# A change to a kernel

A Trainium2 kernel in raw Bass. Each change is traced through the code before it is run; then its result is given, and at the end why.

## The inputs

From the reference program:

~~~python
D_MODEL = 1024
BATCH = 1
SEQ = 512
DEPTH = 1
DEC_BATCH = 8
DEC_SEQ = 1
PAST_LEN = 4096
PAGE_SIZE = 128
D_A = D_MODEL
H_A = 8
DK_A = D_A // H_A
DV_A = D_A // H_A
D_B = D_MODEL
P_B = 64
H_B = D_B // P_B
N_STATE = 128
G_B = 2
CONV_W = 4
D_CONV_A = 2 * D_A
D_CONV_B = D_B + 2 * G_B * N_STATE
D_MIX = D_A + D_B
SPLIT_SIZES = (D_A, D_A, D_A, D_A, H_A, H_A, D_B, D_CONV_B, H_B)
D_PROJ = sum(SPLIT_SIZES)
CHUNK = 128
PEER_HEADS = 8
N_KEYS = 128
N_EXPERTS = N_KEYS * N_KEYS
D_KEY = 256
PEER_TOPK = 16
PEER_BLOCK = 256
EPS = 1e-6
kernel_name = 'hymba_mlstm_ssd_peer_step'
~~~

The reference program's inputs, by name, type and shape:

~~~text
x_prompt: float32 [1, 512, 1024]
x_sample: float32 [8, 1, 1024]
c_prompt: float32 [1, 1024]
c_sample: float32 [8, 1024]
state_mlstm_c: float32 [1, 8, 8, 128, 128]
state_mlstm_n: float32 [1, 8, 8, 128]
state_mlstm_m: float32 [1, 8, 8]
state_mlstm_conv: float32 [1, 8, 3, 2048]
state_ssm: float32 [1, 8, 16, 64, 128]
state_ssm_conv: float32 [1, 8, 3, 1536]
w_ada: float32 [1, 1024, 6144]
b_ada: float32 [1, 6144]
norm1_g: float32 [1, 1024]
norm2_g: float32 [1, 1024]
w_in: float32 [1, 1024, 6688]
mlstm_gate_b: float32 [1, 2, 8]
conv_a_w: float32 [1, 4, 2048]
conv_a_b: float32 [1, 2048]
mlstm_norm_g: float32 [1, 1024]
conv_b_w: float32 [1, 4, 1536]
conv_b_b: float32 [1, 1536]
dt_bias: float32 [1, 16]
a_log: float32 [1, 16]
d_skip: float32 [1, 16]
ssm_norm_g: float32 [1, 1024]
w_out: float32 [1, 2048, 1024]
peer_w_query: float32 [1, 1024, 2048]
peer_sub_keys: float32 [1, 2, 128, 128]
peer_u: float32 [1, 16384, 1024]
peer_v: float32 [1, 16384, 1024]
final_norm_g: float32 [1024]
~~~

## The kernel

This version passes the check below. Parts that the changes do not touch are left out, as marked.

~~~python
from contextlib import ExitStack
import concourse.bass as bass
from concourse import mybir
F32 = mybir.dt.float32
F32R = mybir.dt.float32r
BF16 = mybir.dt.bfloat16
U32 = mybir.dt.uint32
ALU = mybir.AluOpType
ACT = mybir.ActivationFunctionType
AX_X = mybir.AxisListType.X
P = 128
D = 1024
KD = D // P
T = 512
B = 8
N = T + B
HN = N // 2
L = 128
NC = T // L
H_A = 8
H_B = 16
# ... lines 22 to 24 left out
NQ, NK, NV, NO, NZ, NX = 0, 8, 16, 24, 32, 40
SLOTS = 52
IG0, Z0, DT0 = 4096, 4112, 6672
# ... lines 28 to 33 left out
KSCALE = float(P) ** -0.5
V_BADA, V_N1, V_N2, V_CAW = 0, 48, 56, 64
V_CAB, V_CBW, V_CBB, V_GA, V_GB, V_GF = 128, 144, 192, 204, 212, 220
NVEC = 228
class Chain:
    def __init__(self, engine, sem):
        self.engine, self.sem, self.n = engine, sem, 0
    def __call__(self, instruction):
        self.n += 1
        instruction.then_inc(self.sem, 1)
        self.engine.wait_ge(self.sem, self.n)
# ... lines 45 to 51 left out
    def sem(self, name):
        self.semaphores.append(self.nc.alloc_semaphore(name=name))
        return self.semaphores[-1]
# ... lines 55 to 57 left out
        self.nc.all_engine_barrier()
def halves(t):
    return t.rearrange("p (a n) -> p a n", a=2)
def setup_phase(nc, A, S):
# ... lines 62 to 67 stand in the diff
        zeroed, consts, turned, moved, moved_c = sem("zeroed"), sem("consts"), sem("turned"), sem("moved"), sem("moved_c")
        pool_own = sem("pool_own_set")
        loads = [
            (0, 0, A["b_ada"][0].rearrange("(r p) -> r p", p=P)),
# ... lines 72 to 90 left out
        block = ctx.enter_context(nc.Block())
        @block.sync
        def _(sp):
            for tile, at, src in loads:
                sp.dma_start(rows[at:at + src.shape[0], tile, :], src).then_inc(rows_in, 16)
# ... lines 96 to 99 left out
            for at, col, n in ((0, IG0, 8), (32, IG0 + 8, 8), (64, DT0, 16)):
                sp.dma_start(S.wg[:, :, at:at + n], wi[:, :, col:col + n]).then_inc(small_in, 16)
            for row, src in enumerate((A["mlstm_gate_b"][0, 0], A["mlstm_gate_b"][0, 1])):
                sp.dma_start(S.col[0:H_A, row:row + 1], src.rearrange("(a b) -> a b", b=1)).then_inc(small_in, 16)
            for row, name in ((2, "dt_bias"), (3, "a_log"), (4, "d_skip")):
                sp.dma_start(S.col[0:H_B, row:row + 1], A[name][0].rearrange("(a b) -> a b", b=1)).then_inc(small_in, 16)
# ... lines 106 to 108 left out
        def _(pool):
            own = Chain(pool, pool_own)
            own(nc.gpsimd.memset(S.ident[:, :], 0.0))
            nc.gpsimd.affine_select(out=S.ident[:, :], in_=S.ident[:, :], compare_op=ALU.not_equal, fill=1.0,
                                    base=0, pattern=[[-1, P]], channel_multiplier=1).then_inc(consts, 1)
            nc.gpsimd.iota(S.iota[:, :], [[1, P]], base=0, channel_multiplier=0,
                           allow_small_or_imprecise_dtypes=True)
            own(nc.gpsimd.memset(S.far[:, :], 0.0))
            own(nc.gpsimd.affine_select(out=S.far[:, :], in_=S.far[:, :], compare_op=ALU.is_ge, fill=FAR,
                                        base=0, pattern=[[1, P]], channel_multiplier=-1))
# ... lines 119 to 124 stand in the diff
            nc.vector.tensor_copy(S.vec[:, P:NVEC], ps[0][:, P:P + 100])
            nc.vector.tensor_copy(S.xT[:, :, T:N].rearrange("p k b -> p b k"),
                                  ps[0][:, 384:448].rearrange("p (b k) -> p b k", k=KD))
            nc.vector.tensor_copy(S.n0[:, :], ps[0][:, 448:512]).then_inc(moved, 1)
            nc.vector.tensor_copy(S.cbufa[:, 0:384], ps[1][:, 0:384])
            nc.vector.tensor_copy(S.cbufb[:, 0:128], ps[1][:, 384:512])
            nc.vector.tensor_copy(S.cbufb[:, 128:288], ps[2][:, 0:160]).then_inc(moved, 1)
# ... lines 132 to 143 stand in the diff
            pe.wait_ge(rows_in, 16 * len(loads))
            for t in range(10):
                h = height[t]
                mm = nc.tensor.transpose(ps[t // 4][:, t % 4 * P:t % 4 * P + h], rows[0:h, t, :], S.ident[0:h, 0:h])
# ... lines 148 to 150 left out
            for k in range(KD):
                if k >= 5:
                    pe.wait_ge(moved, 2 + k - 4)
                for t in range(NC):
                    mm = nc.tensor.transpose(ps[3 + k % 5][:, t * L:(t + 1) * L], xrow[:, t, k * P:(k + 1) * P], S.ident[:, :])
                mm.then_inc(turned, 1)
def project(nc, name, runs, w, K, X, width, evict):
    cols = 4096 // K
    per = cols // P
    wv = w.rearrange("(k p) n -> p k n", p=P)
    with Phase(nc) as ctx:
        wb = [ctx.enter_context(nc.sbuf_tensor(f"wb{i}_{name}", [P, K, cols], F32)) for i in range(2)]
        ps = [ctx.enter_context(nc.psum_tensor(f"ps{i}_{name}", [P, 2, 512], F32)) for i in range(2)]
        w_in = [ctx.sem(f"w_in{i}_{name}") for i in range(2)]
        product = ctx.sem(f"product_{name}")
        evicted = ctx.sem(f"evicted_{name}")
        block = ctx.enter_context(nc.Block())
        def over_runs(engine, step):
            pairs = 0
            for col, n, chunk in runs:
                with engine.Fori(0, n) as i:
                    for j in range(2):
                        step(i, pairs, j, col, chunk)
                pairs += n
        @block.sync
        def _(sp):
            def load(i, pairs, j, col, _):
                sp.wait_ge(product, 2 * per * i + per * (2 * pairs + j + 1))
                sp.dma_start(wb[j][:, :, :], wv[:, :, bass.ds(i * (2 * cols) + (col + j * cols), cols)]).then_inc(w_in[j], 16)
            over_runs(sp, load)
        @block.tensor
        def _(pe):
            pe.sem_inc(product, 2 * per)
            def multiply(i, pairs, j, *_):
                pe.wait_ge(w_in[j], 16 * i + 16 * (pairs + 1))
# ... lines 186 to 203 left out
def project_split(nc, name, runs, w, XH, XL, out):
    per = 2
    cols = per * P
    wv = w.rearrange("(k p) n -> p k n", p=P)
    with Phase(nc) as ctx:
        sb = lambda n, s, d=F32: ctx.enter_context(nc.sbuf_tensor(f"{n}_{name}", s, d))
        wb = [sb(f"wb{i}", [P, KD, cols]) for i in range(2)]
        wH = [sb(f"wH{i}", [P, KD, P], F32R) for i in range(2)]
        wL = [sb(f"wL{i}", [P, KD, P], F32R) for i in range(2)]
        ps = [ctx.enter_context(nc.psum_tensor(f"ps{i}_{name}", [P, 2, 512], F32)) for i in range(2)]
        w_in = [ctx.sem(f"w_in{i}_{name}") for i in range(2)]
        high, low, product, evicted = (ctx.sem(f"{n}_{name}") for n in ("high", "low", "product", "evicted"))
        block = ctx.enter_context(nc.Block())
        def over_runs(engine, step):
            pairs = 0
            for col, n, chunk in runs:
                with engine.Fori(0, n) as i:
                    for j in range(2):
                        step(i, pairs, j, col, chunk)
                pairs += n
        @block.sync
        def _(sp):
            def load(i, pairs, j, col, _):
                sp.wait_ge(low, 2 * per * i + per * (2 * pairs + j + 1))
                sp.dma_start(wb[j][:, :, :], wv[:, :, bass.ds(i * (2 * cols) + (col + j * cols), cols)]).then_inc(w_in[j], 16)
            over_runs(sp, load)
        @block.scalar
        def _(act):
            def move_high(i, pairs, j, *_):
                act.wait_ge(w_in[j], 16 * i + 16 * (pairs + 1))
                for m in range(per):
                    act.wait_ge(product, 2 * per * i + (2 * per * pairs + j * per + m + 1))
                    nc.scalar.activation(wH[m][:, :, :], wb[j][:, :, m * P:(m + 1) * P], ACT.Copy).then_inc(high, 1)
            over_runs(act, move_high)
        @block.gpsimd
        def _(pool):
            pool.sem_inc(low, 2 * per)
            def move_low(i, pairs, j, *_):
                for m in range(per):
                    pool.wait_ge(high, 2 * per * i + (2 * per * pairs + j * per + m + 1))
                    nc.gpsimd.tensor_tensor(wL[m][:, :, :], wb[j][:, :, m * P:(m + 1) * P], wH[m][:, :, :].bitcast(F32), ALU.subtract).then_inc(low, 1)
            over_runs(pool, move_low)
        @block.tensor
        def _(pe):
            pe.sem_inc(product, 2)
            def multiply(i, pairs, j, *_):
                for m in range(per):
                    c = 2 * per * pairs + j * per + m
                    pe.wait_ge(low, 2 * per * i + (c + 1 + 2 * per))
                    pe.wait_ge(evicted, 2 * per * i + (c + 1))
                    for h in range(2):
                        tok = slice(h * HN, (h + 1) * HN)
                        for k in range(KD):
                            for n, (a, b) in enumerate(((wH, XH), (wH, XL), (wL, XH))):
                                mm = nc.tensor.matmul(ps[m][:, h, 0:HN], a[m][:, k, :], b[:, k, tok],
                                                      start=(k == 0 and n == 0), stop=(k == KD - 1 and n == 2))
                    mm.then_inc(product, 1)
            over_runs(pe, multiply)
        @block.vector
        def _(dve):
            dve.sem_inc(evicted, 2)
            def move(i, pairs, j, _, chunk):
                for m in range(per):
                    c = j * per + m
                    dve.wait_ge(product, 2 * per * i + (2 * per * pairs + c + 1 + 2))
# ... lines 269 to 320 stand in the diff
        ps = ctx.enter_context(nc.psum_tensor(f"ps_{name}", [P, 2, 512], F32))
        squared, summed, scaled, rooted = (ctx.sem(f"{n}_{name}") for n in ("squared", "summed", "scaled", "rooted"))
        act_own = ctx.sem(f"act_own_{name}")
        dve_own = ctx.sem(f"dve_own_{name}")
        block = ctx.enter_context(nc.Block())
        @block.scalar
        def _(act):
# ... lines 328 to 334 left out
            nc.scalar.activation(S.rb[:, :], S.rb[:, :], ACT.Exp, scale=-0.5).then_inc(rooted, 1)
        @block.tensor
        def _(pe):
            for k in range(n_chunks):
                pe.wait_ge(squared, k + 1)
                for h in range(2):
                    mm = nc.tensor.matmul(ps[:, h, 0:HN], S.ones[:, :], sq[:, k % 2, h * HN:(h + 1) * HN],
                                          start=(k == 0), stop=(k == n_chunks - 1))
                mm.then_inc(summed, 1)
        @block.vector
        def _(dve):
            dve.wait_ge(summed, n_chunks)
            nc.vector.tensor_scalar(halves(S.rb[:, :]), ps[:, :, 0:HN], 1.0 / (n_chunks * P), EPS, ALU.mult, ALU.add).then_inc(scaled, 1)
            dve.wait_ge(rooted, 1)
            finish(dve, Chain(dve, dve_own))
# ... lines 350 to 362 left out
def gates_phase(nc, A, S, R, O):
    with Phase(nc) as ctx:
        sem = ctx.sem
        sb = lambda n, s: ctx.enter_context(nc.sbuf_tensor(n, s, F32))
# ... lines 367 to 383 left out
        acted, zeroed, dve_own, act_own, pool_own = sem("acted"), sem("zeroed_gate"), sem("dve_own_gate"), sem("act_own_gate"), sem("pool_own_gate")
        rowed, columned, expanded, spread, out_done = sem("rowed"), sem("columned"), sem("expanded"), sem("spread"), sem("gate_out")
        block = ctx.enter_context(nc.Block())
        @block.gpsimd
        def _(pool):
            own = Chain(pool, pool_own)
            own(nc.gpsimd.memset(pick[:, :, :], 0.0))
            for at in (0, 32):
                own(nc.gpsimd.affine_select(out=pick[:, :, :], in_=pick[:, :, :], compare_op=ALU.not_equal, fill=1.0,
                                            base=-at, pattern=[[-1, H_B], [0, P]], channel_multiplier=1))
            own(nc.gpsimd.tensor_copy(S.pick[:, :, :], pick[:, :, :]))
        @block.tensor
        def _(pe):
            pe.wait_ge(acted, 2)
            for q, r in enumerate((R.a, row["inter"], row["w"], row["em"], R.cum, R.dt, rw, re)):
                n = H_A if q < 4 else H_B
                for c in range(NC):
                    at = (c * 8 + q) * 16
# ... lines 402 to 427 left out
        def _(dve):
# ... lines 429 to 445 left out
            for c in range(NC):
                at = slice(c * L, (c + 1) * L)
# ... lines 448 to 450 left out
            for c in range(NC):
                at = slice(c * L, (c + 1) * L)
# ... lines 453 to 469 left out
            v.tensor_copy(S.mP[:, :], mc[:, NC:NC + 1]).then_inc(rowed, 2)
            dve.wait_ge(acted, 2)
            v.tensor_tensor(xa[:, :, :], bcast(va[:, :], 1, H_A), bcast(S.ident[0:H_A, 0:H_A], 2, 28), ALU.mult)
            v.tensor_tensor(xb[:, :, :], bcast(vb[:, :], 1, H_B), bcast(S.ident[0:H_B, 0:H_B], 2, 21), ALU.mult).then_inc(expanded, 1)
# ... lines 474 to 480 left out
            v.tensor_copy(S.ba[:, :, :].rearrange("p a b -> p (a b)"), pb[:, 0, 0:224])
            v.tensor_copy(S.bb[:, :, :].rearrange("p a b -> p (a b)"), pb[:, 1, 0:336]).then_inc(spread, 1)
        @block.sync
        def _(sp):
            sp.wait_ge(rowed, 2)
            sp.dma_start(O["p_m"][0, 0].rearrange("(h a) -> h a", a=1), S.mP[:, :]).then_inc(out_done, 16)
            sp.dma_start(O["s_m"][0].rearrange("b h -> h b"), S.mS[:, :], allow_slow_non_contiguous=True).then_inc(out_done, 16)
            sp.wait_ge(out_done, 32)
def conv_phase(nc, A, S, O):
    with Phase(nc) as ctx:
# ... lines 491 to 577 stand in the diff
            sp.wait_ge(out_done, 16 * 6)
def mlstm_phase(nc, S, R, O):
    with Phase(nc) as ctx:
        sem = ctx.sem
        sb = lambda n, s: ctx.enter_context(nc.sbuf_tensor(n, s, F32))
# ... lines 583 to 592 left out
        bank = lambda n: ctx.enter_context(nc.psum_tensor(n, [P, 512], F32))
# ... lines 594 to 597 left out
        ones_set, squared, centred, var_ready, rooted, normed, hturned, hmoved, dve_own, act_own, n_out, o_done = (
            sem(n + "_ml") for n in ("ones_set", "squared", "centred", "var_ready", "rooted", "normed", "hturned", "hmoved", "dve_own", "act_own", "n_out", "out_done"))
        block = ctx.enter_context(nc.Block())
        q, k, v = (lambda h, c, s=s: S.proj[:, s + h, c * L:(c + 1) * L] for s in (NQ, NK, NV))
        col = lambda c, quantity, h: S.cols[:, c, quantity, h:h + 1]
# ... lines 603 to 731 left out
        def _(sp):
            sp.wait_ge(c_ready, NC * H_A)
            sp.dma_start(O["p_c"][0, 0].rearrange("h d v -> d h v"), C[:, :, 0:P]).then_inc(o_done, 16)
            sp.wait_ge(n_out, 2)
            sp.dma_start(O["p_n"][0, 0], S.nrow[:, :]).then_inc(o_done, 16)
            sp.wait_ge(o_done, 32)
def ssd_phase(nc, S, R, O):
    with Phase(nc) as ctx:
        sem = ctx.sem
        sb = lambda n, s: ctx.enter_context(nc.sbuf_tensor(n, s, F32))
# ... lines 742 to 750 left out
        bank = lambda n: ctx.enter_context(nc.psum_tensor(n, [P, 512], F32))
        a, cb, py = ([bank(f"{n}{i}_ssd") for i in range(2)] for n in ("a", "cb", "py"))
# ... lines 753 to 756 left out
        block = ctx.enter_context(nc.Block())
        tok = lambda slot, c: S.proj[:, slot, c * L:(c + 1) * L]
        col = lambda c, quantity, h: S.cols[:, c, quantity, h:h + 1]
# ... lines 760 to 879 left out
        def _(sp):
            for g in range(G_B):
                sp.wait_ge(m["so_ready"], g + 1)
                sp.dma_start(O["p_ssm"][0, 0, HG * g:HG * (g + 1)].rearrange("(f a) p n -> (a p) f n", a=2), so[:, :, :]).then_inc(m["o_done"], 16)
            sp.wait_ge(m["o_done"], 16 * G_B)
# ... lines 885 to 888 left out
        sem = ctx.sem
        sb = lambda n, s: ctx.enter_context(nc.sbuf_tensor(n, s, F32))
# ... lines 891 to 898 left out
        nrow = sb("nrow_sm", [64, P])
# ... lines 900 to 905 left out
        block = ctx.enter_context(nc.Block())
# ... lines 907 to 993 left out
            V.tensor_tensor(brow[32:32 + B, :], ph[0:B, :], brow[0:B, :].bitcast(F32), ALU.subtract).then_inc(m["rows"], 1)
# ... lines 995 to 1074 left out
JG = 4
# ... lines 1076 to 1082 left out
        block = ctx.enter_context(nc.Block())
        @block.vector
        def _(dve):
            own = Chain(dve, own_s)
            for k in range(KD):
                nc.vector.scalar_tensor_tensor(out=S.xT[:, k, 0:T], in0=src[:, k, 0:T], scalar=S.mod[:, gate + k, 0:1],
                                               in1=S.xT[:, k, 0:T], op0=ALU.mult, op1=ALU.add)
            own(nc.vector.tensor_tensor(t[:, :, :], src[:, :, T:N], S.mod[:, gate:gate + KD, 1:9], ALU.mult))
            own(nc.vector.tensor_tensor(S.xT[:, :, T:N], S.xT[:, :, T:N], t[:, :, :], ALU.add))
def split_phase(nc, name, src, XH, XL, gates_of=None):
    S = gates_of
    with Phase(nc) as ctx:
        high, low, gated, moved = (ctx.sem(f"{n}_{name}") for n in ("high", "low", "gated", "moved"))
        ps = ctx.enter_context(nc.psum_tensor(f"ps_{name}", [P, 2, 512], F32))
        block = ctx.enter_context(nc.Block())
        @block.scalar
        def _(act):
            for k in range(KD):
                nc.scalar.activation(XH[:, k, :], src[:, k, :], ACT.Copy).then_inc(high, 1)
            if S:
                act.wait_ge(gated, 1)
                nc.scalar.activation(halves(S.gate[:, :]), ps[0:96, :, 0:HN], ACT.Copy).then_inc(moved, 1)
        @block.tensor
        def _(pe):
            if S:
                for h in range(2):
                    for k in range(KD):
                        mm = nc.tensor.matmul(ps[0:96, h, 0:HN], S.wg[:, k, :], src[:, k, h * HN:(h + 1) * HN],
                                              start=(k == 0), stop=(k == KD - 1))
                mm.then_inc(gated, 1)
        @block.vector
        def _(dve):
            for k in range(KD):
                dve.wait_ge(high, k + 1)
                nc.vector.tensor_tensor(XL[:, k, :], src[:, k, :], XH[:, k, :].bitcast(F32), ALU.subtract).then_inc(low, 1)
            dve.wait_ge(low, KD)
# ... lines 1119 to 1123 left out
        ps = [ctx.enter_context(nc.psum_tensor(f"ps_sc{i}", [P, 4, P], F32)) for i in range(4)]
        pk = ctx.enter_context(nc.psum_tensor("pk_sc", [P, 4, P], F32))
        keys_in, keys_t, keys_s, gathered, scored, kept = (ctx.sem(n + "_sc") for n in ("keys_in", "keys_t", "keys_s", "gathered", "scored", "kept"))
        block = ctx.enter_context(nc.Block())
        @block.sync
        def _(sp):
            sp.dma_start(keys[:, :, :], A["peer_sub_keys"][0].rearrange("j k d -> k j d")).then_inc(keys_in, 16)
            sp.wait_ge(keys_in, 16)
        @block.vector
        def _(dve):
            nc.vector.tensor_copy(qs[:, :, :, :].rearrange("p j h b -> p h j b"),
                                  qry[:, :, T:N].rearrange("p (h j) b -> p h j b", j=2)).then_inc(gathered, 1)
# ... lines 1136 to 1164 left out
    LINKS = 19
    def __init__(self, nc, S, name, ctx, rows, H, lists=None):
        sb = lambda n, s, d=F32: ctx.enter_context(nc.sbuf_tensor(f"{n}_{name}", s, d))
        self.nc, self.S, self.H, self.rows = nc, S, H, rows
# ... lines 1169 to 1181 left out
        self.sum = sb("sum", [rows, H])
    def best_of(self, own, half, values, work, top, idx, n):
        V = self.nc.vector
        at = slice(8 * half, 8 * half + 8)
        src = work if half else values
# ... lines 1187 to 1201 left out
        V, n, H = self.nc.vector, self.rows, self.H
# ... lines 1203 to 1224 left out
        V = self.nc.vector
# ... lines 1226 to 1228 left out
        V = self.nc.vector
# ... lines 1230 to 1233 left out
        V = self.nc.vector
# ... lines 1235 to 1242 left out
        self.engine, self.sem, self.i, self.links, self.n = engine, sem, i, links, 0
# ... lines 1244 to 1253 left out
        sb = lambda n, s, d=F32: ctx.enter_context(nc.sbuf_tensor(f"{n}_{name}", s, d))
        self.nc, self.S, self.base, self.pairs, self.bufs, self.dram = nc, S, base, pairs, bufs, hidden_dram
# ... lines 1256 to 1265 left out
        self.turned, self.high, self.low, self.hidden, self.gelued = (ctx.sem(f"{n}_{name}") for n in ("turned", "high", "low", "hidden", "gelued"))
    def load(self, sp, i, p):
        b, per = p % self.bufs, self.pairs // self.bufs
        sp.wait_ge(self.turned, 4 * self.pairs * i + 4 * (p + 1))
        sp.dma_start(self.u[b][:, :, :], self.uv[:, bass.ds(i * (2 * self.pairs) + 2 * (self.base + p), 2), :]).then_inc(self.u_in[b], 16)
# ... lines 1271 to 1273 left out
        p, b, per = u // 2, u // 2 % self.bufs, self.pairs // self.bufs
# ... lines 1275 to 1282 left out
        S = self.S
# ... lines 1284 to 1293 left out
    def move_high(self, act, i, u):
        for x in range(2):
            act.wait_ge(self.turned, 2 * self.units * i + (2 * u + x + 1 + 4 * self.bufs))
            if x == 0:
                act.wait_ge(self.hidden, 2 * self.units * i + (2 * u + 2))
            self.nc.scalar.activation(self.utH[u % 2][:, 4 * x:4 * x + 4, :], self.pt[x][:, :, :], ACT.Copy).then_inc(self.high, 1)
    def gelu(self, act, i, u):
        b, per = u // 2 % self.bufs, self.pairs // self.bufs
# ... lines 1302 to 1320 left out
    def move_low(self, dve, i, u):
        for x in range(2):
            dve.wait_ge(self.high, 2 * self.units * i + (2 * u + x + 1))
            self.nc.vector.tensor_tensor(self.utL[u % 2][:, 4 * x:4 * x + 4, :], self.pt[x][:, :, :],
                                         self.utH[u % 2][:, 4 * x:4 * x + 4, :].bitcast(F32), ALU.subtract).then_inc(self.low, 1)
def topk_phase(nc, A, S, hidden_dram):
    with Phase(nc) as ctx:
        H = Hidden(nc, A, S, "tk", ctx, 0, PAIRS_TK, 3, hidden_dram)
        K = TopK(nc, S, "tk", ctx, P, PH)
# ... lines 1330 to 1337 left out
        block = ctx.enter_context(nc.Block())
        U = H.units
# ... lines 1340 to 1399 left out
        def _(pool):
            with pool.Fori(0, NC) as i:
                pool.wait_ge(m["hit"], 1 * i + 1)
                for h in range(PH):
                    k = slice(h * TOPK, (h + 1) * TOPK)
                    last = nc.gpsimd.tensor_tensor(K.hit[:, k, :], K.hit[:, k, :], bcast(K.cidx[:, h, :], 1, TOPK), ALU.mult)
                last.then_inc(m["picked"], 1)
# ... lines 1407 to 1452 left out
def gate_matrix_phase(nc, A, S, gates, hidden_dram):
    QUADS = (0, 1, 2, 2, 2, 2, 2, 2)
# ... lines 1455 to 1457 left out
    with Phase(nc) as ctx:
        H = Hidden(nc, A, S, "gm", ctx, NC * PAIRS_TK, PAIRS_GM, 2, hidden_dram)
        sb = lambda n, s: ctx.enter_context(nc.sbuf_tensor(n, s, F32))
# ... lines 1461 to 1463 left out
        ps = [ctx.enter_context(nc.psum_tensor(f"ps_gm{i}", [P, 4, P], F32)) for i in range(BANKS)]
        picks, hot, multiplied, staged, stored = (ctx.sem(n + "_gm") for n in ("picks", "hot", "multiplied", "staged", "stored"))
        block = ctx.enter_context(nc.Block())
        gv = gates.rearrange("g i b e -> i b g e")
        U = H.units
        first = [sum(QUADS[:u]) for u in range(U + 1)]
        @block.sync
        def _(sp):
            with sp.Fori(0, NTB) as i:
                for p in range(PAIRS_GM):
                    H.load(sp, i, p)
# ... lines 1475 to 1541 left out
def value_phase(nc, A, S, gates, hidden_dram):
    with Phase(nc) as ctx:
        sem = ctx.sem
        sb = lambda n, s, d=F32: ctx.enter_context(nc.sbuf_tensor(n, s, d))
# ... lines 1546 to 1550 left out
        wH = [sb(f"wH{i}", [P, JG, N], F32R) for i in range(2)]
        wL = [sb(f"wL{i}", [P, JG, N], F32R) for i in range(2)]
        po = [ctx.enter_context(nc.psum_tensor(f"po_v{i}", [P, 2, 512], F32)) for i in range(4)]
        v_in, a_in, g_in = ([sem(f"{n}_in{i}_v") for i in range(2)] for n in "vag")
        high, low, weighted, w_high, w_low, mixed, added, zero = (
            sem(n + "_v") for n in ("high", "low", "weighted", "w_high", "w_low", "mixed", "added", "zero"))
        block = ctx.enter_context(nc.Block())
# ... lines 1558 to 1591 left out
        def _(dve):
# ... lines 1593 to 1604 left out
            def add(i, s, k):
# ... lines 1606 to 1620 left out
        def _(pe):
            pe.sem_inc(mixed, 2 * KD)
            with pe.Fori(0, NG // 2) as i:
                for s in range(2):
                    for kp in range(KD // 2):
                        pe.wait_ge(added, 2 * KD * i + (KD * s + 2 * kp + 2 + KD))
                        for j in range(JG):
# ... lines 1628 to 1630 left out
                            for x in range(2):
                                k = 2 * kp + x
                                cols = slice(k * P, (k + 1) * P)
                                for h in range(2):
                                    tok = slice(h * HN, (h + 1) * HN)
# ... lines 1636 to 1640 left out
def output_phase(nc, S, O, y):
    with Phase(nc) as ctx:
        st = [ctx.enter_context(nc.sbuf_tensor(f"st_out{i}", [P, 2, 512], F32)) for i in range(2)]
        ps = [ctx.enter_context(nc.psum_tensor(f"ps_out{i}", [P, 2, 512], F32)) for i in range(2)]
        turned, moved, done = (ctx.sem(n + "_out") for n in ("turned", "moved", "done"))
        block = ctx.enter_context(nc.Block())
# ... lines 1647 to 1656 left out
        def _(act):
            for t, (_, n, _) in enumerate(tiles):
                act.wait_ge(turned, t + 1)
                if t >= 2:
                    act.wait_ge(done, 16 * (t - 1))
                nc.scalar.activation(st[t % 2][0:n], ps[t % 2][0:n], ACT.Copy).then_inc(moved, 1)
        @block.sync
        def _(sp):
            for t, (_, n, dst) in enumerate(tiles):
                sp.wait_ge(moved, t + 1)
                sp.dma_start(dst, st[t % 2][0:n].rearrange("p a b -> p (a b)")).then_inc(done, 16)
                sp.wait_ge(done, 16 * (t + 1))
class Buffers:
    pass
def program(nc, A, O, gates, hidden_dram):
    S, R = Buffers(), Buffers()
    with ExitStack() as whole:
        def sb(ctx, name, shape, dt=F32):
            t = ctx.enter_context(nc.sbuf_tensor(name, shape, dt))
            return t
        S.ident = sb(whole, "ident", [P, P])
        S.ones = sb(whole, "ones", [P, P])
        S.iota = sb(whole, "iota", [P, P])
        S.vec = sb(whole, "vec", [P, NVEC])
        S.mod = sb(whole, "mod", [P, 48, 9])
        S.rb = sb(whole, "rb", [P, N])
        S.gs = sb(whole, "gs", [P, KD, 9])
        S.xT = sb(whole, "xT", [P, KD, N])
        with ExitStack() as mixers:
            S.far = sb(mixers, "far", [P, P])
            S.wg = sb(mixers, "wg", [P, KD, 96])
# ... lines 1688 to 1704 stand in the diff
            with ExitStack() as ctx:
                hT = S.proj[:, SLOTS - KD:SLOTS, :]
                hH = sb(ctx, "hH_in", [P, KD, N], F32R)
# ... lines 1708 to 1722 stand in the diff
            sample_phase(nc, A, S, O)
            def gain(dve, own):
                for k in range(KD):
                    last = nc.vector.scalar_tensor_tensor(out=S.proj[:, NZ + k, :], in0=S.proj[:, NZ + k, :], scalar=S.vec[:, V_GB + k:V_GB + k + 1],
                                                          in1=S.rb[:, :], op0=ALU.mult, op1=ALU.mult)
                own(last)
            norm_phase(nc, "ssm", S, lambda k: S.proj[:, NZ + k, :], KD, gain)
            mixed = lambda c, bank: nc.scalar.activation(S.proj[:, bass.ds(c + NK, 1), :].rearrange("p c (a n) -> p (c a) n", a=2), bank[:, :, 0:HN], ACT.Copy)
            project(nc, "out", [(0, 2, 0)], A["w_out"][0], 2 * KD, lambda k: S.proj[:, (NQ + k if k < KD else NZ + k - KD), :], N, mixed)
            residual_phase(nc, "r1", S, S.proj[:, NK:NK + KD, :], 16)
        with ExitStack() as experts:
            S.sel = sb(experts, "sel", [P, 3, N])
            S.hH = sb(experts, "hH", [P, KD, N], F32R)
            S.hL = sb(experts, "hL", [P, KD, N], F32R)
# ... lines 1737 to 1748 left out
        S.acc = sb(whole, "acc", [P, KD, N])
# ... lines 1750 to 1767 left out
def kernel(**inputs):
# ... lines 1769 to 1773 left out
    arrays, ins, outs = {}, {}, {}
    for name in _INS:
        a = _np.ascontiguousarray(inputs[name])
        arrays[f"in_{name}_dram"] = a
        ins[name] = nc.dram_tensor(f"in_{name}_dram", a.shape, _mybir.dt.from_np(a.dtype), kind="ExternalInput").ap()
    for i, (name, shape) in enumerate(_OUTS):
        outs[name] = nc.dram_tensor(f"out_{i}_dram", shape, F32, kind="ExternalOutput").ap()
# ... lines 1781 to 1785 left out
~~~

## The check

Each version is built for the chip and then run in the instruction-level simulator with its race detector on. The run must end, and the outputs must be finite and agree with the reference within bounds. A version can fail by a data race, a semaphore race, a deadlock, NaN or inf, wrong values, a read of memory that it has not written, or a refusal by the build. The simulator fills memory that was never written with NaN and refuses most reads of bytes that still belong to an earlier tile. The race detector takes semaphore waits and drains, with what follows from them, as order. Queue order serves between TensorE's matmuls and transposes, except in the row-tile case below; on another engine it does not order a compute instruction's write after an earlier compute instruction's read, whatever the distance. It also counts as data races, when nothing orders them, two engines on one PSUM bank and 32-partition quadrant, reads included; two matmuls from different row tiles of one tiling mode into one bank and quadrant; and two Pool instructions in which different Q7 cores both read or both write the same 16 partitions, the cores being counted from each operand's start partition. A wait on an engine's compute instruction covers its earlier compute instructions. Most reads of SBUF or PSUM bytes last written under another tensor's name are refused, padding included.

## Change 1, to the kernel above

~~~diff
--- before.py
+++ after.py
@@ -62,6 +62,7 @@
     with Phase(nc) as ctx:
         sem = ctx.sem
         rows = ctx.enter_context(nc.sbuf_tensor("rows", [P, 11, P], F32))
+        sil = ctx.enter_context(nc.sbuf_tensor("sil", [P, KD, 10], F32))
         xrow = ctx.enter_context(nc.sbuf_tensor("xrow", [P, NC, D], F32))
         ps = [ctx.enter_context(nc.psum_tensor(f"ps_set{i}", [P, 512], F32)) for i in range(8)]
         rows_in, x_in, small_in = sem("rows_in"), sem("x_in"), sem("small_in")
@@ -119,6 +120,7 @@
         @block.vector
         def _(dve):
             nc.vector.memset(S.wg[:, :, :], 0.0).then_inc(zeroed, 1)
+            nc.vector.memset(sil[:, :, :], 0.0)
             nc.vector.memset(S.ones[:, :], 1.0)
             dve.wait_ge(turned, 3)
             nc.vector.tensor_copy(S.vec[:, 0:P], ps[0][:, 0:P])
@@ -132,12 +134,16 @@
             for k in range(KD):
                 dve.wait_ge(turned, 4 + k)
                 nc.vector.tensor_copy(S.xT[:, k, 0:T], ps[3 + k % 5][:, :]).then_inc(moved, 1)
+            dve.wait_ge(moved_c, 2)
+            nc.vector.tensor_tensor(S.silc[:, :, 10:20], sil[:, :, :], S.silc[:, :, 0:10].bitcast(F32), ALU.subtract)
         @block.scalar
         def _(act):
             act.wait_ge(moved, 1)
-            nc.scalar.activation(S.silc[:, :, 0:1], ps[0][:, 256:264].rearrange("p (k a) -> p k a", a=1), ACT.Silu)
-            nc.scalar.activation(S.silc[:, :, 1:9].rearrange("p k b -> p b k"),
+            nc.scalar.activation(sil[:, :, 0:1], ps[0][:, 256:264].rearrange("p (k a) -> p k a", a=1), ACT.Silu)
+            nc.scalar.activation(sil[:, :, 1:9].rearrange("p k b -> p b k"),
                                  ps[0][:, 264:328].rearrange("p (b k) -> p b k", k=KD), ACT.Silu).then_inc(moved_c, 1)
+            act.wait_ge(moved_c, 1)
+            nc.scalar.activation(S.silc[:, :, 0:10], sil[:, :, :], ACT.Copy).then_inc(moved_c, 1)
         @block.tensor
         def _(pe):
             pe.wait_ge(consts, 1)
@@ -269,52 +275,190 @@
                     nc.vector.tensor_copy(out[:, bass.ds(2 * per * i + (chunk + c), 1), :].rearrange("p c (a n) -> p (c a) n", a=2),
                                           ps[m][:, :, 0:HN]).then_inc(evicted, 1)
             over_runs(dve, move)
+def input_phase(nc, A, S, XH, XL):
+    per = 2
+    cols = per * P
+    wv = A["w_in"][0].rearrange("(k p) n -> p k n", p=P)
+    conv_b, conv_a = (16, V_CBW, 12, V_CBB), (0, V_CAW, 16, V_CAB)
+    runs = [(Z0 + D, 3, NX, conv_b), (0, 4, NQ, conv_a), (2 * D, 2, NV, None), (3 * D, 2, NO, ACT.Sigmoid), (Z0, 2, NZ, ACT.Silu)]
+    with Phase(nc) as ctx:
+        sb = lambda n, s, d=F32: ctx.enter_context(nc.sbuf_tensor(f"{n}_in", s, d))
+        wb = [sb(f"wb{i}", [P, KD, cols]) for i in range(2)]
+        wH = [sb(f"wH{i}", [P, KD, P], F32R) for i in range(2)]
+        wL = [sb(f"wL{i}", [P, KD, P], F32R) for i in range(2)]
+        y = sb("y", [P, 2, T])
+        ps = [ctx.enter_context(nc.psum_tensor(f"ps{i}_in", [P, 2, 512], F32)) for i in range(2)]
+        w_in = [ctx.sem(f"w_in{i}_in") for i in range(2)]
+        high, low, product, evicted, own, convd, used = (ctx.sem(f"{n}_in") for n in ("high", "low", "product", "evicted", "dve_own", "convd", "used"))
+        block = ctx.enter_context(nc.Block())
+        slot = lambda i, first: S.proj[:, bass.ds(2 * per * i + first, 1), :]
+        split = lambda t: t.rearrange("p c (a n) -> p (c a) n", a=2)
+        def over_runs(engine, step, peel=False):
+            chunks = 0
+            for r, run in enumerate(runs):
+                n = run[1] - (peel and r == len(runs) - 1)
+                with engine.Fori(0, n) as i:
+                    for c in range(2 * per):
+                        step(i, chunks + c, c, run, False)
+                chunks += 2 * per * run[1]
+            if peel:
+                for c in range(2 * per):
+                    step(run[1] - 1, chunks - 2 * per * run[1] + c, c, run, c == 2 * per - 1)
+        @block.sync
+        def _(sp):
+            def load(i, n, c, run, _):
+                if c % per == 0:
+                    sp.wait_ge(low, 2 * per * i + (n + per))
+                    sp.dma_start(wb[c // per][:, :, :], wv[:, :, bass.ds(i * (2 * cols) + (run[0] + c * P), cols)]).then_inc(w_in[c // per], 16)
+            over_runs(sp, load)
+        @block.scalar
+        def _(act):
+            def move_high(i, n, c):
+                j = c // per % 2
+                if c % per == 0:
+                    act.wait_ge(w_in[j], 16 * i + 16 * (n // (2 * per) + 1))
+                act.wait_ge(product, 2 * per * i + (n + 1))
+                nc.scalar.activation(wH[c % per][:, :, :], wb[j][:, :, c % per * P:(c % per + 1) * P], ACT.Copy).then_inc(high, 1)
+            def step(i, n, c, run, last):
+                if not last:
+                    move_high(i, n + 1, c + 1)
+                _, _, first, then = run
+                if isinstance(then, tuple):
+                    act.wait_ge(convd, 2 * per * i + (n + 1))
+                    nc.scalar.activation(slot(i, first + c)[:, :, 0:T], y[:, c % 2:c % 2 + 1, :], ACT.Silu).then_inc(used, 1)
+                elif then is not None:
+                    act.wait_ge(product, 2 * per * i + (n + 1 + 2))
+                    act.wait_ge(evicted, 2 * per * i + (n + 2))
+                    nc.scalar.activation(split(slot(i, first + c)), ps[c % per][:, :, 0:HN], then).then_inc(evicted, 1)
+            act.sem_inc(used, 2)
+            act.wait_ge(product, 1)
+            move_high(0, 0, 0)
+            over_runs(act, step, peel=True)
+        @block.gpsimd
+        def _(pool):
+            pool.sem_inc(low, 2 * per)
+            def move_low(i, n, c, *_):
+                pool.wait_ge(high, 2 * per * i + (n + 1))
+                nc.gpsimd.tensor_tensor(wL[c % per][:, :, :], wb[c // per][:, :, c % per * P:(c % per + 1) * P], wH[c % per][:, :, :].bitcast(F32),
+                                        ALU.subtract).then_inc(low, 1)
+            over_runs(pool, move_low)
+        @block.tensor
+        def _(pe):
+            pe.sem_inc(product, 2)
+            def multiply(i, n, c, *_):
+                pe.wait_ge(low, 2 * per * i + (n + 1 + 2 * per))
+                pe.wait_ge(evicted, 2 * per * i + (n + 1))
+                for h in range(2):
+                    tok = slice(h * HN, (h + 1) * HN)
+                    for k in range(KD):
+                        for p, (a, b) in enumerate(((wH, XH), (wH, XL), (wL, XH))):
+                            mm = nc.tensor.matmul(ps[c % per][:, h, 0:HN], a[c % per][:, k, :], b[:, k, tok],
+                                                  start=(k == 0 and p == 0), stop=(k == KD - 1 and p == 2))
+                mm.then_inc(product, 1)
+            over_runs(pe, multiply)
+        @block.vector
+        def _(dve):
+            V = nc.vector
+            dve.sem_inc(evicted, 2)
+            LINKS = 4
+            def step(i, n, c, run, _):
+                _, _, first, then = run
+                if then is not None and not isinstance(then, tuple):
+                    return
+                x = slot(i, first + c)
+                dve.wait_ge(product, 2 * per * i + (n + 1 + 2))
+                V.tensor_copy(split(x), ps[c % per][:, :, 0:HN]).then_inc(evicted, 1)
+                if then is None:
+                    return
+                raw, taps, stride, bias = then
+                col = lambda at: S.vec[:, bass.ds(2 * per * i + (at + c), 1)]
+                yc = y[:, c % 2:c % 2 + 1, :]
+                link = lambda k: dve.wait_ge(own, 2 * per * LINKS * i + (LINKS * n + k))
+                dve.wait_ge(evicted, 2 * per * i + (n + 1 + 2))
+                dve.wait_ge(used, 2 * per * i + (n + 1))
+                V.tensor_scalar(yc, x[:, :, 0:T], col(taps + 3 * stride), col(bias), ALU.mult, ALU.add).then_inc(own, 1)
+                V.tensor_copy(S.raw[:, bass.ds(2 * per * i + (raw + c), 1), :], x[:, :, T - 3:N]).then_inc(own, 1)
+                link(2)
+                for j in (2, 1, 0):
+                    d = 3 - j
+                    tap = V.scalar_tensor_tensor(out=yc[:, :, d:T], in0=x[:, :, 0:T - d], scalar=col(taps + j * stride),
+                                                 in1=yc[:, :, d:T], op0=ALU.mult, op1=ALU.add)
+                    if j:
+                        tap.then_inc(own, 1)
+                        link(2 + d)
+                    else:
+                        tap.then_inc(convd, 1)
+            over_runs(dve, step)
 def bcast(ap, dim, n):
     return ap.unsqueeze(dim).to_broadcast(ap.shape[:dim] + (n,) + ap.shape[dim:])
 class Modulation:
-    COLS = 2
+    WIDE = 20
+    PER = 16
     def __init__(self, nc, A, S, name, ctx, first, n):
-        self.nc, self.S, self.first, self.n, self.blocks = nc, S, first, n, n // self.COLS
-        self.w = [ctx.enter_context(nc.sbuf_tensor(f"w{i}_{name}", [P, KD, self.COLS * P], F32)) for i in range(2)]
-        self.bank = ctx.enter_context(nc.psum_tensor(f"bank_{name}", [P, 512], F32))
+        self.nc, self.S, self.first, self.n, self.banks = nc, S, first, n, n // self.PER
+        sb = lambda n, d=F32: [ctx.enter_context(nc.sbuf_tensor(f"{n}{i}_{name}", [P, KD, P], d)) for i in range(2)]
+        self.w, self.high_w, self.low_w = sb("w"), sb("wH", F32R), sb("wL", F32R)
+        self.bank = [ctx.enter_context(nc.psum_tensor(f"bank{i}_{name}", [P, 512], F32)) for i in range(self.banks)]
+        self.sum = ctx.enter_context(nc.sbuf_tensor(f"sum_{name}", [P, self.PER, 9], F32))
         self.w_in = [ctx.sem(f"w_in{i}_{name}") for i in range(2)]
-        self.product, self.modded = ctx.sem(f"product_{name}"), ctx.sem(f"modded_{name}")
+        self.high, self.low, self.product, self.modded = (ctx.sem(f"{n}_{name}") for n in ("high", "low", "product", "modded"))
         self.view = A["w_ada"][0].rearrange("(k p) n -> p k n", p=P)
     def load(self, sp):
-        cols = self.COLS * P
-        with sp.Fori(0, self.blocks // 2) as i:
+        with sp.Fori(0, self.n // 2) as i:
             for j in range(2):
-                sp.wait_ge(self.product, 2 * i + (j + 1))
-                sp.dma_start(self.w[j][:, :, :], self.view[:, :, bass.ds(i * (2 * cols) + (self.first * P + j * cols), cols)]).then_inc(self.w_in[j], 16)
+                sp.wait_ge(self.low, 2 * i + (j + 1))
+                sp.dma_start(self.w[j][:, :, :], self.view[:, :, bass.ds(i * (2 * P) + (self.first + j) * P, P)]).then_inc(self.w_in[j], 16)
+    def move_high(self, act):
+        act.sem_inc(self.product, 2)
+        with act.Fori(0, self.n // 2) as i:
+            for j in range(2):
+                act.wait_ge(self.w_in[j], 16 * i + 16)
+                act.wait_ge(self.product, 2 * i + (j + 1))
+                self.nc.scalar.activation(self.high_w[j][:, :, :], self.w[j][:, :, :], ACT.Copy).then_inc(self.high, 1)
+    def move_low(self, queue, engine):
+        queue.sem_inc(self.low, 2)
+        with queue.Fori(0, self.n // 2) as i:
+            for j in range(2):
+                queue.wait_ge(self.high, 2 * i + (j + 1))
+                engine.tensor_tensor(self.low_w[j][:, :, :], self.w[j][:, :, :], self.high_w[j][:, :, :].bitcast(F32), ALU.subtract).then_inc(self.low, 1)
     def multiply(self, pe):
-        pe.sem_inc(self.product, 2)
-        with pe.Fori(0, self.blocks // 2) as i:
-            for j in range(2):
-                pe.wait_ge(self.w_in[j], 16 * i + 16)
-                for m in range(self.COLS):
+        for bank in range(self.banks):
+            with pe.Fori(0, self.PER // 2) as i:
+                for j in range(2):
+                    pe.wait_ge(self.low, 2 * i + (bank * self.PER + j + 3))
+                    at = i * (2 * self.WIDE) + j * self.WIDE
                     for k in range(KD):
-                        mm = self.nc.tensor.matmul(self.bank[:, bass.ds(i * (2 * self.COLS * 9) + (j * self.COLS + m) * 9, 9)],
-                                                   self.w[j][:, k, m * P:(m + 1) * P], self.S.silc[:, k, :], start=(k == 0), stop=(k == KD - 1))
-                mm.then_inc(self.product, 1)
-    def keep(self, dve):
-        at = slice(self.first, self.first + self.n)
-        dve.wait_ge(self.product, self.blocks + 2)
-        self.nc.vector.tensor_tensor(self.S.mod[:, at, :], self.bank[:, 0:9 * self.n].rearrange("p (c s) -> p c s", s=9),
-                                     bcast(self.S.vec[:, V_BADA + self.first:V_BADA + self.first + self.n], 2, 9), ALU.add).then_inc(self.modded, 1)
-        dve.wait_ge(self.modded, 1)
+                        self.nc.tensor.matmul(self.bank[bank][:, bass.ds(at, self.WIDE)], self.high_w[j][:, k, :],
+                                              self.S.silc[:, k, :], start=(k == 0), stop=False)
+                        mm = self.nc.tensor.matmul(self.bank[bank][:, bass.ds(at, self.WIDE // 2)], self.low_w[j][:, k, :],
+                                                   self.S.silc[:, k, 0:self.WIDE // 2], start=False, stop=(k == KD - 1))
+                    mm.then_inc(self.product, 1)
+    def keep(self, dve, own):
+        V = self.nc.vector
+        dve.wait_ge(self.product, self.n + 2)
+        for bank in range(self.banks):
+            c0 = self.first + bank * self.PER
+            parts = self.bank[bank][:, 0:self.WIDE * self.PER].rearrange("p (c s) -> p c s", s=self.WIDE)
+            own(V.tensor_tensor(self.sum[:, :, :], parts[:, :, 0:9], bcast(self.S.vec[:, V_BADA + c0:V_BADA + c0 + self.PER], 2, 9), ALU.add))
+            own(V.tensor_tensor(self.S.mod[:, c0:c0 + self.PER, :], self.sum[:, :, :], parts[:, :, 10:19], ALU.add))
 def modulation_phase(nc, A, S):
     with Phase(nc) as ctx:
         M = Modulation(nc, A, S, "ada", ctx, 0, 16)
+        dve_own = ctx.sem("dve_own_ada")
         block = ctx.enter_context(nc.Block())
         @block.sync
         def _(sp):
             M.load(sp)
+        @block.scalar
+        def _(act):
+            M.move_high(act)
         @block.tensor
         def _(pe):
             M.multiply(pe)
         @block.vector
         def _(dve):
-            M.keep(dve)
+            M.move_low(dve, nc.vector)
+            M.keep(dve, Chain(dve, dve_own))
 def norm_phase(nc, name, S, X, n_chunks, finish):
     with Phase(nc) as ctx:
         sq = ctx.enter_context(nc.sbuf_tensor(f"sq_{name}", [P, 2, N], F32))
@@ -491,87 +635,57 @@
         M = Modulation(nc, A, S, "ada2", ctx, 16, 32)
         sem = ctx.sem
         sb = lambda n, s: ctx.enter_context(nc.sbuf_tensor(n, s, F32))
-        y = sb("y_conv", [P, 4, T])
         ys = sb("ys_conv", [P, 28, B])
         ts = sb("ts_conv", [P, 28, B])
-        raw = sb("raw_conv", [P, 28, 3 + B])
         tail = sb("tail_conv", [32, 28 * P])
-        ps = [ctx.enter_context(nc.psum_tensor(f"ps_conv{i}", [P, 512], F32)) for i in range(7)]
-        first, convd, used, dve_own, act_own = sem("first_tap"), sem("convd"), sem("silu_done"), sem("dve_own_conv"), sem("act_own_conv")
-        kept, tailed, rowed, out_done = sem("raw_kept"), sem("tail_turned"), sem("tail_moved"), sem("conv_out")
-        samples = sem("samples_convd")
+        ps = [ctx.enter_context(nc.psum_tensor(f"ps_conv{i}", [P, 512], F32)) for i in range(6)]
+        dve_own, tailed, rowed, out_done, samples = (sem(n) for n in ("dve_own_conv", "tail_turned", "tail_moved", "conv_out", "samples_convd"))
         block = ctx.enter_context(nc.Block())
-        slot = lambda i: i if i < 16 else NX + i - 16
-        def tap(i, j):
-            return S.vec[:, V_CAW + 16 * j + i:V_CAW + 16 * j + i + 1] if i < 16 else S.vec[:, V_CBW + 12 * j + i - 16:V_CBW + 12 * j + i - 15]
-        def bias(i):
-            return S.vec[:, V_CAB + i:V_CAB + i + 1] if i < 16 else S.vec[:, V_CBB + i - 16:V_CBB + i - 15]
+        @block.gpsimd
+        def _(pool):
+            M.move_low(pool, nc.gpsimd)
         @block.scalar
         def _(act):
-            for i in range(28 + 2):
-                if i < 28:
-                    if i >= 4:
-                        act.wait_ge(used, i - 3)
-                    nc.scalar.activation(y[:, i % 4, :], S.proj[:, slot(i), 0:T], ACT.Identity, bias=bias(i), scale=tap(i, 3)).then_inc(first, 1)
-                if i >= 2:
-                    act.wait_ge(convd, i - 1)
-                    nc.scalar.activation(S.proj[:, slot(i - 2), 0:T], y[:, (i - 2) % 4, :], ACT.Silu).then_inc(used, 1)
+            M.move_high(act)
             act.wait_ge(samples, 1)
             nc.scalar.activation(S.proj[:, 0:16, T:N], ys[:, 0:16, :], ACT.Silu)
-            nc.scalar.activation(S.proj[:, NX:NX + 12, T:N], ys[:, 16:28, :], ACT.Silu)
-            for k in range(KD):
-                nc.scalar.activation(S.proj[:, NZ + k, :], S.proj[:, NZ + k, :], ACT.Silu)
-            for k in range(KD):
-                last = nc.scalar.activation(S.proj[:, NO + k, :], S.proj[:, NO + k, :], ACT.Sigmoid)
-            last.then_inc(used, 1)
+            nc.scalar.activation(S.proj[:, NX:NX + 12, T:N], ys[:, 16:28, :], ACT.Silu).then_inc(samples, 1)
         @block.vector
         def _(dve):
             own = Chain(dve, dve_own)
             v = nc.vector
-            v.tensor_copy(raw[:, 0:16, :], S.proj[:, 0:16, T - 3:N])
-            v.tensor_copy(raw[:, 16:28, :], S.proj[:, NX:NX + 12, T - 3:N]).then_inc(kept, 1)
-            dve.wait_ge(kept, 1)
             for lo, n, w, b, buf in ((0, 16, V_CAW, V_CAB, S.cbufa), (16, 12, V_CBW, V_CBB, S.cbufb)):
                 o = ys[:, lo:lo + n, :]
                 t = ts[:, lo:lo + n, :]
                 bv = buf[:, :].rearrange("p (b j r) -> p j r b", b=B, j=3)
-                own(v.tensor_tensor(o, raw[:, lo:lo + n, 3:11], bcast(S.vec[:, w + 3 * n:w + 4 * n], 2, B), ALU.mult))
+                own(v.tensor_tensor(o, S.raw[:, lo:lo + n, 3:11], bcast(S.vec[:, w + 3 * n:w + 4 * n], 2, B), ALU.mult))
                 own(v.tensor_tensor(o, o, bcast(S.vec[:, b:b + n], 2, B), ALU.add))
                 for j in range(3):
                     own(v.tensor_tensor(t, bv[:, j], bcast(S.vec[:, w + j * n:w + (j + 1) * n], 2, B), ALU.mult))
                     own(v.tensor_tensor(o, o, t, ALU.add))
             dve.sem_inc(samples, 1)
-            for i in range(28):
-                dve.wait_ge(first, i + 1)
-                for j in (2, 1, 0):
-                    d = 3 - j
-                    ins = v.scalar_tensor_tensor(out=y[:, i % 4, d:T], in0=S.proj[:, slot(i), 0:T - d], scalar=tap(i, j),
-                                                 in1=y[:, i % 4, d:T], op0=ALU.mult, op1=ALU.add)
-                    if j:
-                        own(ins)
-                    else:
-                        ins.then_inc(convd, 1)
-            dve.wait_ge(used, 29)
-            v.tensor_scalar(S.proj[:, NK:NK + 8, :], S.proj[:, NK:NK + 8, :], KSCALE, None, ALU.mult).then_inc(rowed, 1)
             for i in range(7):
                 dve.wait_ge(tailed, i + 1)
-                v.tensor_copy(tail[0:11, i * 512:(i + 1) * 512], ps[i][0:11, :]).then_inc(rowed, 1)
-            M.keep(dve)
+                v.tensor_copy(tail[0:11, i * 512:(i + 1) * 512], ps[i % 6][0:11, :]).then_inc(rowed, 1)
+            v.tensor_scalar(S.proj[:, NK:NK + 8, 0:T], S.proj[:, NK:NK + 8, 0:T], KSCALE, None, ALU.mult)
+            dve.wait_ge(samples, 2)
+            v.tensor_scalar(S.proj[:, NK:NK + 8, T:N], S.proj[:, NK:NK + 8, T:N], KSCALE, None, ALU.mult)
+            M.keep(dve, own)
         @block.tensor
         def _(pe):
-            pe.wait_ge(kept, 1)
             for i in range(28):
-                mm = nc.tensor.transpose(ps[i // 4][0:11, i % 4 * P:i % 4 * P + P], raw[:, i, :], S.ident[:, :])
+                if i == 24:
+                    pe.wait_ge(rowed, 1)
+                mm = nc.tensor.transpose(ps[i // 4 % 6][0:11, i % 4 * P:i % 4 * P + P], S.raw[:, i, :], S.ident[:, :])
                 if i % 4 == 3:
                     mm.then_inc(tailed, 1)
             M.multiply(pe)
         @block.sync
         def _(sp):
-            n = 0
-            for key, src, cols, at in (("conva", A["state_mlstm_conv"], 2048, 0), ("convb", A["state_ssm_conv"], 1536, 2048)):
+            for key, src in (("conva", A["state_mlstm_conv"]), ("convb", A["state_ssm_conv"])):
                 sp.dma_start(O["s_" + key][0, :, 0:2, :], src[0, :, 1:3, :]).then_inc(out_done, 16)
             M.load(sp)
-            sp.wait_ge(rowed, 8)
+            sp.wait_ge(rowed, 7)
             for key, cols, at in (("conva", 2048, 0), ("convb", 1536, 2048)):
                 sp.dma_start(O["p_" + key][0, 0], tail[0:3, at:at + cols]).then_inc(out_done, 16)
                 sp.dma_start(O["s_" + key][0, :, 2, :], tail[3:11, at:at + cols]).then_inc(out_done, 16)
@@ -1688,17 +1802,14 @@
             S.col = sb(mixers, "col", [H_B, 5])
             S.gate = sb(mixers, "gate", [96, N])
             S.m0T = sb(mixers, "m0T", [H_A, B])
-            S.silc = sb(mixers, "silc", [P, KD, 9])
+            S.silc = sb(mixers, "silc", [P, KD, 20], F32R)
+            S.raw = sb(mixers, "raw", [P, 28, 3 + B])
             S.n0 = sb(mixers, "n0", [P, 64])
             S.cbufa = sb(mixers, "cbufa", [P, 384])
             S.cbufb = sb(mixers, "cbufb", [P, 288])
             S.ea = sb(mixers, "ea", [H_B, 1])
             S.mS = sb(mixers, "mS", [H_A, B])
             S.mP = sb(mixers, "mP", [H_A, 1])
-            S.cols = sb(mixers, "cols", [P, NC, 8, H_B])
-            S.ba = sb(mixers, "ba", [P, H_A, 28])
-            S.bb = sb(mixers, "bb", [P, H_B, 21])
-            S.nrow = sb(mixers, "nrow", [H_A, P])
             setup_phase(nc, A, S)
             modulation_phase(nc, A, S)
             S.proj = sb(mixers, "proj", [P, SLOTS, N])
@@ -1708,15 +1819,20 @@
                 hL = sb(ctx, "hL_in", [P, KD, N], F32R)
                 norm_phase(nc, "n1", S, lambda k: S.xT[:, k, :], KD, modulate(nc, S, hT, V_N1, 0, 8))
                 split_phase(nc, "split1", hT, hH, hL, gates_of=S)
-                project_split(nc, "in", [(0, 8, 0), (Z0, 5, NZ)], A["w_in"][0], hH, hL, S.proj)
-            R.a = sb(mixers, "row_a", [H_A, N])
-            R.M = sb(mixers, "row_M", [H_A, N])
-            R.cum = sb(mixers, "row_cum", [H_B, N])
-            R.dt = sb(mixers, "row_dt", [H_B, N])
+                input_phase(nc, A, S, hH, hL)
+            S.cols = sb(mixers, "cols", [P, NC, 8, H_B])
+            S.ba = sb(mixers, "ba", [P, H_A, 28])
+            S.bb = sb(mixers, "bb", [P, H_B, 21])
+            S.nrow = sb(mixers, "nrow", [H_A, P])
             R.split_M = sb(mixers, "split_M", [SPLIT, T], F32R)
             R.split_cum = sb(mixers, "split_cum", [SPLIT, T], F32R)
             S.pick = sb(mixers, "pick", [SPLIT, H_B, P], F32R)
-            gates_phase(nc, A, S, R, O)
+            with ExitStack() as rows:
+                R.a = sb(rows, "row_a", [H_A, N])
+                R.M = sb(rows, "row_M", [H_A, N])
+                R.cum = sb(rows, "row_cum", [H_B, N])
+                R.dt = sb(rows, "row_dt", [H_B, N])
+                gates_phase(nc, A, S, R, O)
             conv_phase(nc, A, S, O)
             mlstm_phase(nc, S, R, O)
             ssd_phase(nc, S, R, O)
~~~

### Trace

1. Hunks in order.
- Setup: new `sil` [P,8,10]; DVE memset of it; ACT writes Silu to `sil`, then copies to `S.silc[:, :, 0:10]`; DVE writes the residue to columns 10:20; `moved_c` now reaches 2.
- `input_phase`: replaces `project_split(... "in" ...)`; buffers wb, wH, wL, y, two 2-bank `ps`; semaphores w_in, high, low, product, evicted, own, convd, used; writes `S.proj` and `S.raw`.
- `Modulation`: split-precision weights, 20 columns per chunk, 16 chunks per bank; `modulation_phase` gains an ACT block.
- `conv_phase`: the 28-tile convolution, the `raw` copy and the whole-tile activations go; 6 `ps` banks instead of 7, Pool block added, `rowed` 8 becomes 7.
- `program`: `silc` is 20 wide F32R, `S.raw` is new, `cols/ba/bb/nrow` are allocated later, and the four row tensors sit in a shorter scope.

2. Setup. Does the memset of `sil` race with ACT's writes? ACT starts with `act.wait_ge(moved, 1)`; that increment is on a later DVE copy, and a wait covers earlier instructions. Both Silus precede the first `moved_c` increment, ACT waits for 1 and copies (2). DVE waits for 2 before reading `sil` and `silc`. Column 9 is zero from the memset, so all 20 columns are written and finite. DVE reaches that wait after its `xT` copies, and ACT needs only `moved` 1, so no printed cycle. Readers of `moved_c` in omitted lines cannot be checked.

3. `Modulation` counts. `low` starts at 2; chunk c brings it to c+3. Load c waits c+1: load 2 waits 3, so chunk 0 has been subtracted and, through `high`, copied. `move_high` waits `product` ≥ c+1: chunk 2 waits 3, that is PE chunk 0. PE waits `2*i + (bank*16 + j + 3)` = c+3; at bank 1, i=7, j=1, c=31, it waits 34, which is 2+32. `low_w` reuse is covered because `high` c already waited for PE c-2.

4. Is `product` raced, since ACT makes the initial increment and PE the others? PE's first increment needs `low` 3, which needs `high` 1, issued after `act.sem_inc(self.product, 2)`. The order is closed by that chain. `keep` waits n+2.

5. PSUM of `Modulation`. at = 40i+20j, last 300, end 320 of 512: one bank. The wide matmul at k=0 has start and clears the bank's bits, then sets 20 columns; the second, on columns 0:10 with `start=False`, adds. Later chunks clear bits of finished chunks only, not data, as the Trainium skill's PSUM page states. No matmul on columns 10:20 has `stop` set; the same page gives that flag no observable effect on hardware. Result: Wh·xh + Wl·xh in 0:9 and Wh·xl in 10:19, exactly what `keep` adds. Each `keep` instruction has one PSUM input; `own` orders the reuse of `sum`. The moving widths are 20 and 10, and all operands are F32R written as F32R.

6. `input_phase`, weights. `low` starts at 4. SP loads at c=0 and 2, waiting n+2: load for n=4 waits 6, meaning chunks 0 and 1 subtracted. ACT's lookahead: at c=3, `move_high(i, n+1, 4)` gives j=0, wait 16i+16((chunks+4)/4+1); for chunks=0, i=0 that is 32, the second load of wb0. Correct. Run boundaries are multiples of 4, so the next run continues. `product` starts at 2; high n waits n+1, PE chunk n-2. PE waits `low` n+5 and `evicted` n+1, both one-for-one.

7. The peel. Total chunks 4(3+4+2+2+2)=52. The last run's loop runs once, n=44..47; the peel uses i=1 and 44+c, giving 48..51, and the last step issues no lookahead. High increments: 1+51=52, matching Pool and PE. Columns: 5136+1536=6672=DT0; slots 40..51, 0..15, 16..23, 24..31, 32..39. hT's slots 44..51 are overwritten only after `split_phase` ended with a barrier.

8. Convolution. Chunk n: the copy raises `evicted` to n+3, DVE waits for that; `used` ≥ n+1 starts at 2, so chunk 2 waits 3, Silu of chunk 0, and y[0] is free. `own` gains 2 then 1 then 1: links 4n+2, 4n+3, 4n+4; chunk 27 ends at 112. The last tap increments `convd`. ACT waits n+1 before overwriting the slot, and by then the raw copy is done through link(2). Taps: j of conv_b at V_CBW+12j+c+4i, conv_a at V_CAW+16j+..., the old `tap` addresses. Raw tiles 16..27 and 0..15 are all written, 11 wide.

9. `evicted` has two incrementers. DVE serves n=0..35 and ACT 36..51. ACT's first waits `evicted` ≥ 38 = 2+36, so every DVE increment precedes it. DVE waits on `evicted` only in n<28. No wait can be met by an increment of one engine or, instead, by an increment of the other. Deadlock? ACT at step n first needs PE n-1, then DVE or PE n; `high` n was issued one step earlier, and PE n needs eviction n-2, done in ACT's step n-2 at worst. No cycle. Bank conflicts: the reader has `ps[n%2]`, PE has the other until `evicted`.

10. Operand legality. `col` is a register-offset [P,1] scalar in `tensor_scalar` and `scalar_tensor_tensor`. The Trainium skill does not say whether an offset in a register is refused there. This stays a risk, not a fault. Two pointer scalars share F32, and SBUF inputs start at partition 0.

11. `conv_phase`. PSUM: 2+6=8 banks. Transpose 24 returns to ps[0] after `rowed` ≥ 1, the copy of ps[0]; DVE reads it again at i=6 after `tailed` 7. DVE reaches that first copy after the ys chain, with no ACT dependency. `samples`: DVE 1, ACT 2 after waiting for 1. DVE's wait for 2 needs ACT past `move_high`, which needs SP, Pool and PE; PE needs only `rowed` 1. No cycle. DVE's scaling on 0:T and ACT's writes on T:N are disjoint bytes; the T:N scaling waits for 2. SP's `rowed` 7 matches seven tail copies, `out_done` 96 matches six DMAs. The removed Silu and Sigmoid on NZ and NO are done in `input_phase` over all N.

12. Space in `input_phase`, bytes per partition. Whole: 512·3+912+1728+2080+288+16640=23184. Mixers: 512+3072+20+2080+32+640+1232+256+1536+1152+4+32+4=10572. proj 108160; hH, hL 33280. Sum 175196. Phase: 16384+8192+8192+4096=36864. Total 212060, about 212160 with 32-byte rounding, against about 208 KiB. It fits by under 1 KiB; the 4800 bytes moved later are needed for that. `conv_phase`: 141916+4800+4096+8192=159004, plus 24576+576+896+896+14336 = 200284. Fits. The gates phase grows by 1584 bytes; its locals are omitted.

13. Row tensors leave scope after `gates_phase`. `mlstm_phase` and `ssd_phase` still receive R; their reads are omitted, so use of `R.M` or `R.cum` there cannot be excluded. The printed lines keep `split_M`, `split_cum` and `pick` alive.

14. Weighing. No printed fault was found. The riskiest new access is ACT's Silu from `y` over a slot that DVE's taps read, closed by `act.wait_ge(convd, 2 * per * i + (n + 1))`. Remaining risks are the narrow space margin, the register-held scalar offsets and the unseen R readers. The forecast is a pass.

Verdict before the run: it passes the check (chance of passing: 80 in 100).

### Result

The version passed the check.

## Why change 1 passed

A near version failed with a semaphore race:

~~~text
SemaphoreRace: Activation (I-958) increments semaphore 105:evicted_in from 38 to 39 and is not ordered after PE (I-1924)'s wait for it >= 38, which can be met by DVE (I-2952) (incremented it to 38) and also by this update: on hardware the wait may pass after either.
~~~

From that version to this one:

~~~diff
--- before.py
+++ after.py
@@ -329,4 +329,5 @@
                 elif then is not None:
                     act.wait_ge(product, 2 * per * i + (n + 1 + 2))
+                    act.wait_ge(evicted, 2 * per * i + (n + 2))
                     nc.scalar.activation(split(slot(i, first + c)), ps[c % per][:, :, 0:HN], then).then_inc(evicted, 1)
             act.sem_inc(used, 2)
~~~

The easiest place to break was the change of evictor on `evicted` in `input_phase`. The semaphore starts at 2. DVE evicts chunks 0 to 35 and brings it to 38; ACT evicts chunks 36 to 51. PE's wait for chunk 37, `pe.wait_ge(evicted, 2 * per * i + (n + 1))`, asks for 38, meaning that chunk 35 is out of `ps[1]`.

ACT's other wait at chunk 36 asks `product` for 39. That shows that PE finished chunk 36, and PE itself had asked `evicted` only for 37, which is chunk 34. So `product` does not order ACT's first increment after DVE's last one. If ACT came first, PE's wait for 38 could pass with chunk 35 still in its bank.

The added line `act.wait_ge(evicted, 2 * per * i + (n + 2))` asks for 38 at chunk 36, so all 36 DVE increments come before ACT's first. Without that line, the near version's message names exactly this: Activation goes from 38 to 39, unordered with PE's wait for 38, which DVE can meet. The rule, from the message, is that a wait must not be one that can be met by one engine's increment and also, instead, by an unordered increment of another engine.

On a chip. No chip run of this version is shown, and a pass in the simulator leaves that open.

The trace in hindsight. The forecast was right. Step 9 decided it: ACT's first wait is 38 = 2 + 36, after every DVE increment, which is the line that the near version lacks. Step 14 ranked the Silu over the slot as the riskiest access, though the near version's run points to the handover of step 9. The pass settles, for this checker, the less than 1 KiB left in step 12, the register-offset scalars of step 10 and the unseen readers of steps 2 and 13. Step 13 rested on left-out lines.

To carry over. When one semaphore's increments pass from one engine to another, check that the new engine's first increment is ordered after the old engine's full count, as by a wait for it, or after the consumer's waits that the old engine's increments are to meet; a wait on the consumer's product count here reached back only to chunk 34, not 35.
